# A change to a kernel

A Trainium2 kernel in raw Bass. Each change is traced through the code before it is run; then its result is given, and at the end why.

## The inputs

From the reference program:

~~~python
D_MODEL = 1024
BATCH = 1
SEQ = 2048
DEPTH = 1
MEM_LEN = 256
GLA_HEADS = 4
GLA_DK = D_MODEL // 16
GLA_DV = D_MODEL // 8
GLA_KW = GLA_HEADS * GLA_DK
GLA_WIDTH = GLA_HEADS * GLA_DV
GLA_GATE_RANK = 16
GLA_TAU = 16.0
GLA_CHUNK = 64
CONV_CH = D_MODEL // 4
CONV_WIDTH = 3
XA_HEADS = 4
XA_DH = D_MODEL // 16
XA_WIDTH = XA_HEADS * XA_DH
MIX_WIDTH = GLA_WIDTH + CONV_CH + XA_WIDTH
IN_SIZES = (GLA_KW, GLA_KW, GLA_WIDTH, GLA_WIDTH, GLA_GATE_RANK,
            CONV_CH, CONV_CH, CONV_CH, XA_WIDTH)
IN_COLS = sum(IN_SIZES)
D_FF = 4 * D_MODEL
LN_EPS = 1e-5
RMS_EPS = 1e-6
kernel_name = "hybrid_gla_shortconv_memxattn_deepnorm"
_drawn_inputs = setup_inputs
def setup_inputs(seed: int = 0) -> dict:
    key = jax.random.key(seed)
    ks = jax.random.split(key, 20)
    f32 = jnp.float32
    beta = (8.0 * DEPTH) ** -0.25
    def nrm(k, shape, scale):
        return jax.random.normal(k, shape, f32) * scale
    L = DEPTH
    return {
        "x": jax.random.normal(ks[0], (BATCH, SEQ, D_MODEL), f32),
        "mem": jax.random.normal(ks[1], (BATCH, MEM_LEN, D_MODEL), f32),
        "w_in": nrm(ks[2], (L, D_MODEL, IN_COLS), D_MODEL ** -0.5),
        "w_gate_up": nrm(ks[3], (L, GLA_GATE_RANK, GLA_KW), GLA_GATE_RANK ** -0.5),
        "b_gate": nrm(ks[4], (L, GLA_KW), 0.1),
        "conv_w": nrm(ks[5], (L, CONV_WIDTH, CONV_CH), CONV_WIDTH ** -0.5),
        "gla_norm_g": 1.0 + nrm(ks[6], (L, GLA_DV), 0.02),
        "w_mem_kv": nrm(ks[7], (L, D_MODEL, 2 * XA_WIDTH), D_MODEL ** -0.5),
        "w_out": nrm(ks[8], (L, MIX_WIDTH, D_MODEL), beta * MIX_WIDTH ** -0.5),
        "ln1_g": 1.0 + nrm(ks[9], (L, D_MODEL), 0.02),
        "ln1_b": nrm(ks[10], (L, D_MODEL), 0.02),
        "w_ff1": nrm(ks[11], (L, D_MODEL, D_FF), D_MODEL ** -0.5),
        "w_ff2": nrm(ks[12], (L, D_FF, D_MODEL), beta * D_FF ** -0.5),
        "ln2_g": 1.0 + nrm(ks[13], (L, D_MODEL), 0.02),
        "ln2_b": nrm(ks[14], (L, D_MODEL), 0.02),
    }
def setup_inputs(seed=0):
    import zlib
    import numpy as np
    out = dict(_drawn_inputs(seed))
    spreads = {}
    factors = {'b_gate': 6.1,
     'gla_norm_g': 22.899,
     'ln1_g': 2.734,
     'ln1_b': 2.766,
     'ln2_g': 7.522,
     'ln2_b': 7.883,
     'mem': 3.957,
     'w_mem_kv': 3.886}
    for name, (base, spread) in spreads.items():
        noise = np.random.default_rng([zlib.crc32(name.encode()), seed]).standard_normal(out[name].shape)
        drawn = base * np.exp(spread * noise) if base else spread * noise
        out[name] = __import__('jax').numpy.asarray(drawn.astype(out[name].dtype))
    for name, factor in factors.items():
        out[name] = (out[name] * factor).astype(out[name].dtype)
    return out
~~~

## The kernel

This version passes the check below. Parts that the changes do not touch are left out, as marked.

~~~python
from contextlib import ExitStack
import concourse.bass as bass
from concourse import mybir
F32 = mybir.dt.float32
F32R = mybir.dt.float32r
U8 = mybir.dt.uint8
ALU = mybir.AluOpType
ACT = mybir.ActivationFunctionType
AX_X = mybir.AxisListType.X
P = 128
BLK = 512
CH = 128
NCH = BLK // CH
LEVELS = [1, 2, 4, 8, 16, 32, 64]
DK, DV, HEADS = 64, 128, 4
RANK = 16
LN_EPS, RMS_EPS = 1e-5, 1e-6
ALPHA = 2.0 ** 0.25
TAU = 16.0
RAW = 2
RING = 4
J_OUT_A, J_XQ, J_Q, J_OUT_B, J_K, J_C0, J_H0, J_V = 0, 4, 6, 8, 12, 14, 15, 16
J_B0, J_G0, J_G1, J_C1, J_H1, J_B1, J_G2, J_G3 = range(20, 28)
GATE_TILE = [J_G0, J_G1, J_G2, J_G3]
SC_XT, SC_XA, SC_GLA, SC_USES = 0, 4, 12, 20
# ... lines 26 to 32 stand in the diff
Y_TILE = [6, 7, 4, 0, 1, 5, 2, 3]
class Shared:
    pass
def three_products(pe):
    def three(dst, a_hi, a_lo, b_hi, b_lo, first, last, onto=False):
        pe.matmul(dst, a_hi, b_lo, start=first, stop=False, skip_group_check=onto)
        pe.matmul(dst, a_lo, b_hi, start=False, stop=False, skip_group_check=onto)
        return pe.matmul(dst, a_hi, b_hi, start=False, stop=last, skip_group_check=onto)
    return three
def hybrid_layer(nc, x, mem, w_in, w_gate_up, b_gate, conv_w, gla_norm_g, w_mem_kv, w_out,
                 ln1_g, ln1_b, w_ff1, w_ff2, ln2_g, ln2_b, normed, out):
    S, D = x.shape[1], x.shape[2]
    KT = D // P
    NBLK = S // BLK
# ... lines 47 to 61 left out
    SLOT_COL = {J_Q: 0, J_Q + 1: 128, J_K: 256, J_K + 1: 384, J_XQ: COL_XQ, J_XQ + 1: COL_XQ + 128,
# ... lines 63 to 72 left out
    with ExitStack() as ctx:
        def sb(name, shape, dt=F32):
            return ctx.enter_context(nc.sbuf_tensor(name, shape, dt))
        def sem(name):
            return ctx.enter_context(nc.semaphore(name))
# ... lines 78 to 80 left out
        ident = sb("ident", [P, P])
# ... lines 82 to 93 left out
        with ExitStack() as expand:
            def expand_sb(name, shape, dt=F32):
                return expand.enter_context(nc.sbuf_tensor(name, shape, dt))
# ... lines 97 to 109 left out
            with ExitStack() as early:
                early.enter_context(nc.sbuf_tensor("x_lo_first", [P, 3, 7, 512], F32R))
# ... lines 112 to 116 left out
        with ExitStack() as contract:
            def contract_sb(name, shape, dt=F32):
                return contract.enter_context(nc.sbuf_tensor(name, shape, dt))
# ... lines 120 to 126 left out
        y_hi = sb("y_hi", [P, KT, BLK], F32R)
        y_lo = sb("y_lo", [P, KT, BLK], F32R)
        xT_hi = sb("xT_hi", [P, KT, BLK], F32R)
        xT_lo = sb("xT_lo", [P, KT, BLK], F32R)
        qT = sb("qT", [P, 2, BLK])
        kT = sb("kT", [P, 2, BLK])
        v_rows = sb("v_rows", [P, NCH, HEADS * DV])
        xqT = sb("xqT", [P, 2, BLK])
        u = sb("u", [P, 2, BLK + 2])
        gate = sb("gate", [P, 2, BLK])
        k_dec = sb("k_dec", [P, BLK])
        b_last = sb("b_last", [P, 2, NCH])
# ... lines 139 to 147 stand in the diff
        y_raw = sb("y_raw", [P, 2, BLK])
        xy_raw = sb("xy_raw", [P, 2, BLK])
        xp = sb("xp", [P, 4, M])
        xpT = sb("xpT", [P, 2, 4 * P])
        k_dec_rows = xp[:, 0:2, :].rearrange("p a (b n) -> p (a b) n", n=P)
        probs = xpT[:, 0, 0:2 * CH]
        mkT = sb("mkT", [P, 2, M])
        mv = sb("mv", [P, 2, 256])
        masks = sb("masks", [P, 6, 2 * 64], U8)
# ... lines 157 to 163 left out
        head_sum = few[:, 24:26]
# ... lines 165 to 171 left out
        sc_banks = ctx.enter_context(nc.psum_tensor("sc", [P, 2, 512], F32))
        sc = [sc_banks[:, i, :] for i in range(2)]
        ob = ctx.enter_context(nc.psum_tensor("ob", [P, 512], F32))
# ... lines 175 to 178 left out
        main_free = [sem(f"main_free{i}") for i in range(RING)]
        sc_done = [sem(f"sc_done{i}") for i in range(2)]
        sc_free = [sem(f"sc_free{i}") for i in range(2)]
        ob_done, ob_free = sem("ob_done"), sem("ob_free")
        aux_done, aux_free = sem("aux_done"), sem("aux_free")
        x_landed = [sem(f"x_landed{i}") for i in range(4)]
        res_landed = [sem(f"res_landed{i}") for i in range(4)]
        stored = [sem(f"stored{i}") for i in range(4)]
        mem_landed = [sem(f"mem_landed{i}") for i in range(2)]
        small_landed, const_done, const_step = sem("small_landed"), sem("const_done"), sem("const_step")
        xt_hi_done = sem("xt_hi_done")
        low_hi_done, low_split = sem("low_hi_done"), sem("low_split")
# ... lines 191 to 197 stand in the diff
        act_step, dve_step, xy_copied = sem("act_step"), sem("dve_step"), sem("xy_copied")
        ff.banks, ff.main_banks, ff.sc_banks = [sc[0], sc[1], ob, aux], main_banks, sc_banks
        ff.main, ff.xg_banks = main, [[sc[0], sc[1]], [ob, aux]]
        ff.col_landed = sem("col_landed")
        ff.x_piece_landed = [sem(f"x_piece_landed{i}") for i in range(2)]
        ff.xg_done, ff.x_evac, ff.x_sum = sem("xg_done"), sem("x_evac"), sem("x_sum")
        ff.x_hi_done, ff.x_lo_done = sem("x_hi_done"), sem("x_lo_done")
        ff.w1_landed = [sem(f"w1_landed{i}") for i in range(4)]
        ff.w_sum, ff.slot_used = sem("w_sum"), sem("slot_used")
        ff.sem, ff.raw, ff.w_hi, ff.w_lo, ff.ident, ff.eps_ln = sem, raw, w_hi, w_lo, ident, eps_ln
        ff.hi_done, ff.lo_done, ff.row_used = hi_done, lo_done, row_used
        ff.main_free, ff.main_done, ff.stored = main_free, main_done, stored
        ff.first_slot = 28 * NBLK + 4
        ff.h_dram = nc.dram_tensor("h_dram", (2, 7, 16, P, 512), F32, kind="Internal").ap()
        ff.t_dram = nc.dram_tensor("t_dram", (4, 16, P, 512), F32, kind="Internal").ap()
        ff.xop_dram = nc.dram_tensor("xop_dram", (P, 4, 7, 512), F32, kind="Internal").ap()
        block = ctx.enter_context(nc.Block())
        def mixer_blocks_over(eng):
            eng.wait_ge(lo_done, 28 * NBLK)
            eng.wait_ge(yhi_ready, 8 * NBLK)
            eng.wait_ge(y_ready, 8 * NBLK)
            eng.wait_ge(main_done, 28 * NBLK - 4)
            eng.wait_ge(aux_done, AUX_USES * NBLK)
        def slot_n(t, j):
            if isinstance(t, int) and t == 0 and j < 8:
                return j
            return 28 * t - 4 + j
        def turn(t, j):
            if isinstance(t, int) and t == 0 and j < 8:
                return j // 4
            return 7 * t - 1 + j // 4
        def raw_turn(t, j):
            if isinstance(t, int) and t == 0 and j < 8:
                return j // RAW
            return (4 // RAW) * (7 * t - 1) + j // RAW
        def following(t, j):
            if isinstance(t, int) and t == 0 and j < 8:
                return 0, j + 8
            return (t, j + 4) if j + 4 < 28 else (t + 1, j + 4 - 28)
        def level_view(tile, s):
            return tile.rearrange("p (n w) -> p n w", w=2 * s)
        class Steps:
            def __init__(self, eng, semaphore, base):
                self.eng, self.semaphore, self.base, self.count = eng, semaphore, base, 0
            def mark(self, ins):
                ins.then_inc(self.semaphore, 1)
                self.count += 1
            def settle(self):
                self.eng.wait_ge(self.semaphore, self.base + self.count)
        @block.sync
        def _(sp):
            def load(t, j, source):
# ... lines 250 to 252 left out
                dst = raw[:, j % RAW, :].rearrange("p (k n) -> p k n", k=shape[1])
                sp.dma_start(dst, source).then_inc(raw_landed[j % RAW], 16)
            for i in range(4):
                src = wkv_v[:, :, P * i:P * i + P] if i < 2 else wkv_v[:, 4 * (i - 2):4 * (i - 2) + 4, 256:512]
# ... lines 257 to 276 left out
        def _(pool):
            pool.memset(ident[:, :], 0.0).then_inc(const_step, 1)
            pool.dma_start(rows[:, 2, :], mem[0, 0:P, :]).then_inc(mem_landed[0], 16)
            pool.wait_ge(const_step, 1)
            pool.affine_select(out=ident[:, :], in_=ident[:, :], compare_op=ALU.not_equal, fill=1.0, base=0,
                               pattern=[[-1, P]], channel_multiplier=1).then_inc(const_done, 1)
# ... lines 283 to 287 left out
            pool.memset(eps_ln[:, :], LN_EPS).then_inc(const_done, 1)
            for dst, src in ((low_raw, win_v[:, :, COL_LOW:COL_LOW + RANK]),
# ... lines 290 to 293 left out
                with nc.allow_non_contiguous_dma(reason="a few short rows, once"):
                    pool.dma_start(dst, src).then_inc(small_landed, 16)
# ... lines 296 to 299 left out
            for dst, src in ((ff.g1_col, ln1_g), (ff.b1_col, ln1_b)):
                with nc.allow_non_contiguous_dma(reason="one value a partition, once"):
                    pool.dma_start(dst[:, :], src[0].rearrange("(k p) -> p k", p=P)).then_inc(ff.col_landed, 16)
            pool.memset(mask_f, 1.0).then_inc(const_step, 1)
            for m in range(2):
                pool.wait_ge(sc_done[0], m + 1)
                pool.wait_ge(sc_done[1], m + 1)
                pool.dma_start(rows[:, 2 + m, :], x_rows[P * (2 + m):P * (3 + m), :]).then_inc(x_landed[2 + m], 16)
            pool.wait_ge(const_step, 2)
            for l, s in enumerate(LEVELS[:6]):
# ... lines 310 to 313 left out
            for l, s in enumerate(LEVELS[:6]):
# ... lines 315 to 318 left out
            pool.tensor_copy(masks[:, :, 0:64], mask_f)
            pool.tensor_copy(masks[:, :, 64:128], mask_f).then_inc(const_done, 1)
            def load_rows(t, j, landed):
                pool.nop(nofuse=True)
                pool.dma_start(rows[:, j, :], x_rows[bass.ds(BLK * t + P * j, P), :]).then_inc(landed[j], 16)
            def transposed(t, j):
                pool.wait_ge(sc_done[0], SC_USES * t + 2 + SC_XT + j + 1)
                pool.wait_ge(sc_done[1], SC_USES * t + 2 + SC_XT + j + 1)
            def store_normed(t, j):
# ... lines 328 to 350 stand in the diff
                pool.nop(nofuse=True)
                pool.tensor_tensor(y_lo[:, Y_TILE[i], :], src, y_hi[:, Y_TILE[i], :].bitcast(F32), ALU.subtract
                                   ).then_inc(y_ready, 1)
# ... lines 354 to 370 stand in the diff
                    store_normed(t, j)
# ... lines 372 to 378 stand in the diff
                mixer_block(t, t + 1, x_landed)
            mixer_block(NBLK - 1, NBLK - 1, res_landed)
            mixer_blocks_over(pool)
            for j in range(4):
                pool.wait_ge(stored[j], 32)
            for q in range(8):
                if q >= 2:
                    pool.wait_ge(ff.xg_done, 2 * (q - 1) if q < 7 else 14)
# ... lines 387 to 392 left out
        def _(pe):
            three = three_products(pe)
            def transposes(u_sc, j):
                for b in range(2):
                    pe.wait_ge(sc_free[b], u_sc)
                    for k in range(4):
                        src = rows[:, j, P * (4 * b + k):P * (4 * b + k) + P]
                        ins = pe.transpose(sc[b][:, P * k:P * k + P], src, ident[:, :])
                    ins.then_inc(sc_done[b], 1)
            def column_quarter(t, j, q):
                if q == 0:
                    pe.wait_ge(lo_done, slot_n(t, j) + 1)
                    pe.wait_ge(main_free[j % 4], turn(t, j))
# ... lines 406 to 415 left out
            def row_piece(t, j0, i, c, a_hi, a_lo, kt0):
# ... lines 417 to 419 left out
                if i == 0:
                    pe.wait_ge(main_free[c], turn(t, j0))
                hi = w_hi[:, j % RING, :].rearrange("p (k n) -> p k n", k=2)
                lo = w_lo[:, j % RING, :].rearrange("p (k n) -> p k n", k=2)
                tok = slice(P * c, P * c + P)
                for k in range(2):
                    ins = three(main[c][:, :], a_hi[:, kt0 + k, tok], a_lo[:, kt0 + k, tok], hi[:, k, :],
# ... lines 427 to 429 left out
                elif c == 3:
                    ins.then_inc(row_used, 1)
            def output_piece(t, j0, i, c):
                if j0 == J_OUT_A and c == 0:
                    pe.wait_ge(y_ready, 8 * (t - 1) + K_READY[i])
                row_piece(t, j0, i, c, y_hi, y_lo, 2 * K_ORDER[i])
            def aux_turn(t, use):
                pe.wait_ge(aux_free, AUX_USES * t + use)
            def transpose_k(t, hp):
                pe.wait_ge(prep_ready, 2 * t + hp + 1)
                aux_turn(t, AUX_GLA + AUX_PAIR * hp)
                for c in range(NCH):
                    ins = pe.transpose(aux[:, P * c:P * c + P], k_dec[:, CH * c:CH * c + CH], ident[:, :])
                ins.then_inc(aux_done, 1)
            def score(t, hp, c):
# ... lines 445 to 454 stand in the diff
                        k_side = k_lev[:, l - 1, tok]
# ... lines 456 to 466 stand in the diff
                for e in range(2):
                    pe.wait_ge(sc_free[e], SC_USES * t + 2 + SC_GLA + 4 * hp + c + 1)
                pe.wait_ge(ob_free, OB_USES * t + OB_GLA + 4 * hp + c)
                aux_turn(t, AUX_GLA + AUX_PAIR * hp + 1 + c)
                if hp == 0:
                    pe.wait_ge(main_free[c], turn(t, J_V) + 1)
# ... lines 473 to 479 stand in the diff
                                start=True, stop=True)
                ins.then_inc(aux_done, 1)
            def mean_square(t, hp, e):
                aux_turn(t, AUX_GLA + AUX_PAIR * hp + 5 + e)
                pe.wait_ge(sq_ready, 4 * t + 2 * hp + e + 1)
                pe.matmul(aux[:, :], ones[:, :], rr[:, e, :], start=True, stop=True).then_inc(aux_done, 1)
            def xattn_score(t, j):
                if j == 0:
                    for i in range(2):
                        pe.wait_ge(main_free[i], turn(t, J_XQ) + 1)
                for e in range(2):
                    pe.wait_ge(sc_free[e], SC_USES * t + 2 + SC_XA + 2 * j)
                    for i in range(2):
                        ins = pe.matmul(sc[e][:, M * i:M * i + M], xqT[64 * e:64 * e + 64, i, P * j:P * j + P],
                                        mkT[64 * e:64 * e + 64, i, :], start=True, stop=True)
                    ins.then_inc(sc_done[e], 1)
            def xattn_transpose(t, j):
                pe.wait_ge(xp_ready, 4 * t + j + 1)
                for m in range(2):
                    pe.wait_ge(sc_free[m], SC_USES * t + 2 + SC_XA + 2 * j + 1)
                    for h in range(4):
                        ins = pe.transpose(sc[m][:, P * h:P * h + P], xp[:, h, P * m:P * m + P], ident[:, :])
                    ins.then_inc(sc_done[m], 1)
            def xattn_attend(t, j):
                pe.wait_ge(sc_free[0], SC_USES * t + 2 + SC_XA + 2 * j + 2)
                pe.wait_ge(sc_free[1], SC_USES * t + 2 + SC_XA + 2 * j + 2)
                pe.wait_ge(ob_free, OB_USES * t + OB_XA + j)
                for i in range(2):
                    for m in range(2):
                        ins = pe.matmul(ob[:, 2 * P * i:2 * P * i + 2 * P], mv[:, m, P * i:P * i + P],
                                        xpT[:, m, 2 * P * i:2 * P * i + 2 * P], start=(m == 0), stop=(m == 1))
                ins.then_inc(ob_done, 1)
            def mixer_block(t, with_out):
                def x_transposes(j):
                    pe.wait_ge(x_landed[j], 16 * (t + 1))
                    transposes(SC_USES * t + 2 + SC_XT + j, j)
# ... lines 516 to 520 left out
                pe.wait_ge(sc_free[0], SC_USES * t + 2 + 4)
                pe.wait_ge(sc_free[1], SC_USES * t + 2 + 4)
# ... lines 523 to 587 left out
            pe.wait_ge(const_done, 1)
# ... lines 589 to 591 left out
            pe.wait_ge(sc_free[0], 2)
            pe.wait_ge(sc_free[1], 2)
# ... lines 594 to 600 left out
            for i in range(2):
                pe.wait_ge(lo_done, 3 + i)
                for m in range(2):
                    for k in range(4):
                        tok = slice(P * m, P * m + P)
# ... lines 606 to 610 left out
            pe.wait_ge(const_done, 2)
# ... lines 612 to 615 left out
            pe.wait_ge(sc_free[0], SC_USES * NBLK + 2)
            pe.wait_ge(sc_free[1], SC_USES * NBLK + 2)
            pe.wait_ge(ob_free, OB_USES * NBLK)
            pe.wait_ge(aux_free, AUX_USES * NBLK)
            for piece in range(32):
                half, i, c = piece // 16, piece // 4 % 4, piece % 4
                if half == 0 and c == 0:
                    pe.wait_ge(y_ready, 8 * (NBLK - 1) + K_READY[i])
# ... lines 624 to 626 left out
        def reuse(eng, t, j):
# ... lines 628 to 635 left out
            if isinstance(t, int) and t == NBLK and p >= 4:
# ... lines 637 to 642 left out
        def _(act):
# ... lines 644 to 651 left out
            def xT_part(n, uses, b, j):
                act.wait_ge(sc_done[b], uses + 1)
                act.activation(xT_hi[:, 4 * b:4 * b + 4, P * j:P * j + P],
                               sc[b][:, :].rearrange("p (k n) -> p k n", k=4), ACT.Copy).then_inc(xt_hi_done, 1)
            def gate_in(t, i):
                if i < 2 and isinstance(t, int) and t == 0:
                    act.wait_ge(const_done, 3)
                    return
                if i in (2, 5):
                    j = J_H0 if i == 2 else J_H1
                    act.wait_ge(main_free[j % 4], turn(t, j) + 1)
                else:
                    act.wait_ge(yraw_ready, 6 * t + {0: -1, 1: 0, 3: 2, 4: 3}[i])
            def y_part(t, i):
                if i < 2:
                    if not (isinstance(t, int) and t == 0):
                        tile_done(t, J_OUT_B + 3)
                    src = xy_raw[:, i, :]
                    act.wait_ge(xy_copied, 4 * t + 4)
                    act.wait_ge(ob_free, OB_USES * t + OB_XA + 4)
                else:
                    act.wait_ge(yraw_ready, 6 * t + i - 2 + 1)
                    src = y_raw[:, i % 2, :]
                act.activation(y_hi[:, Y_TILE[i], :], src, ACT.Copy).then_inc(yhi_ready, 1)
            def gate_copy(t, h, steps):
                act.wait_ge(aux_done, AUX_USES * t + AUX_GATE + h + 1)
                act.activation(gate[:, h, :], aux[:, :], ACT.Identity, bias=gate_bias[:, h:h + 1]
                               ).then_inc(aux_free, 1)
                act.wait_ge(aux_free, AUX_USES * t + AUX_GATE + h + 1)
                act.wait_ge(on_ready, 4 * t)
                steps.mark(act.activation(rr[:, h, :], gate[:, h, :], ACT.Abs))
                steps.settle()
                steps.mark(act.activation(rr[:, h, :], rr[:, h, :], ACT.Exp, scale=-1.0))
                steps.settle()
# ... lines 686 to 692 stand in the diff
                    act.activation(view, view, ACT.Exp, scale=1.0 / TAU)
                act.activation(k_top[:, :, :], k_top[:, :, :], ACT.Exp, scale=1.0 / TAU)
                act.activation(k_dec[:, :], k_dec[:, :], ACT.Exp, scale=1.0 / TAU)
                if hp == 1:
                    act.wait_ge(ob_done, OB_USES * t + OB_GLA + 4)
                act.activation(q_dec[:, :], gate[:, hp, :], ACT.Exp, scale=1.0 / TAU)
                act.activation(decay_last[:, :], b_last[:, hp, :], ACT.Exp, scale=1.0 / TAU).then_inc(exp_ready, 1)
            def copy_k_dec(t, hp):
# ... lines 701 to 703 left out
            def copy_o(t, hp, c):
# ... lines 705 to 707 left out
                act.activation(oT[:, :, CH * c:CH * c + CH], ob[:, 0:2 * CH].rearrange("p (e n) -> p e n", e=2),
# ... lines 709 to 714 left out
            def inverse_rms(t, hp, e):
                use = AUX_USES * t + AUX_GLA + AUX_PAIR * hp + 5 + e
                act.wait_ge(aux_done, use + 1)
                act.activation(rr[:, e, :], aux[:, :], ACT.Ln, scale=1.0 / DV, bias=eps_rms[:, :]).then_inc(aux_free, 1)
                act.wait_ge(aux_free, use + 1)
                act.activation(rr[:, e, :], rr[:, e, :], ACT.Exp, scale=-0.5).then_inc(rms_ready, 1)
            def sigmoid(t, g, steps):
                tile_done(t, GATE_TILE[g])
                use = (1, 2, 4, 5)[g]
                gate_in(t, use)
                buf = gin[:, use % 2, :]
                steps.mark(act.activation(buf, main[GATE_TILE[g] % 4][:, :], ACT.Exp, scale=-1.0))
                steps.settle()
                steps.mark(act.activation(buf, buf, ACT.Ln, bias=ones[:, 0:1]))
                steps.settle()
                act.activation(buf, buf, ACT.Exp, scale=-1.0).then_inc(gin_ready, 1)
            def conv_c(t, ch):
# ... lines 732 to 734 left out
                act.activation(gin[:, ch, :], main[j % 4][:, :], ACT.Copy).then_inc(main_free[j % 4], 1)
            def copy_tile(t, j, dst, scale=1.0):
                tile_done(t, j)
                act.activation(dst, main[j % 4][:, :], ACT.Copy, scale=scale).then_inc(main_free[j % 4], 1)
            def normalise(t, c, steps):
                act.wait_ge(ln_stats, 4 * (t - 1) + c + 1)
                steps.mark(act.activation(rstd[:, c:c + 1], mvar[:, c, 1:2], ACT.Ln, bias=eps_ln[:, :]))
# ... lines 742 to 748 left out
            def mixer_block(t, with_out, steps):
# ... lines 750 to 759 left out
                act.wait_ge(y_ready, 8 * t)
# ... lines 761 to 767 left out
                for j in range(4):
                    act.wait_ge(xmax_ready, 4 * t + j + 1)
                    for e in range(2):
                        act.wait_ge(sc_done[e], SC_USES * t + 2 + SC_XA + 2 * j + 1)
# ... lines 772 to 775 left out
                        ins.then_inc(sc_free[e], 1)
                    act.wait_ge(sc_done[0], SC_USES * t + 2 + SC_XA + 2 * j + 2)
                    act.activation(xpT[:, 0, :], sc[0][:, :], ACT.Copy).then_inc(sc_free[0], 1)
# ... lines 779 to 789 left out
                    for e in range(2):
                        r = slice(64 * e, 64 * e + 64)
                        src = ob[r, :].rearrange("p (i e n) -> p i e n", i=2, e=2)[:, :, e, :]
# ... lines 793 to 863 left out
            for i in range(4):
                act.wait_ge(main_done, i + 1)
                if i < 2:
                    act.activation(mkT[:, i, :], main[i][:, 0:M], ACT.Copy).then_inc(main_free[i], 1)
                    split(0, 4 + i)
                else:
                    act.activation(mv[:, i - 2, :], main[i][:, 0:256], ACT.Copy).then_inc(main_free[i], 1)
            act.wait_ge(const_done, 2)
# ... lines 872 to 907 left out
        def _(dve):
# ... lines 909 to 916 left out
            def xT_part(n, b, j):
                dve.wait_ge(xt_hi_done, n + 1)
                dst = (slice(None), slice(4 * b, 4 * b + 4), slice(P * j, P * j + P))
                dve.tensor_tensor(xT_lo[dst], sc[b][:, :].rearrange("p (k n) -> p k n", k=4), xT_hi[dst].bitcast(F32),
                                  ALU.subtract).then_inc(sc_free[b], 1)
            def log_decays(t, hp, steps):
                dve.wait_ge(soft_ready, 2 * t + hp + 1)
                steps.mark(dve.scalar_tensor_tensor(out=gate[:, hp, :], in0=gate[:, hp, :], scalar=0.0,
                                                    in1=rr[:, hp, :], op0=ALU.min, op1=ALU.subtract))
                steps.settle()
                for c in range(NCH):
                    steps.mark(dve.tensor_tensor_scan(gate[:, hp, CH * c:CH * c + CH], ones[:, :],
                                                      gate[:, hp, CH * c:CH * c + CH], 0.0, ALU.mult, ALU.add))
                steps.settle()
                steps.mark(dve.tensor_copy(b_last[:, hp, :], gate[:, hp, CH - 1:BLK:CH]))
                steps.settle()
            def exponents_q(t, hp):
# ... lines 934 to 940 stand in the diff
                s = LEVELS[l]
                return k_top[:, :, :] if l == 6 else level_view(k_lev[:, l - 1, :], s)[:, :, 0:s]
            def exponents_k(t, hp):
                for l in range(1, 7):
                    s = LEVELS[l]
                    b = level_view(gate[:, hp, :], s)
                    ref = b[:, :, s - 1:s].to_broadcast([P, BLK // (2 * s), s])
                    dve.tensor_tensor(k_side(l), ref, b[:, :, 0:s], ALU.subtract)
                dve.tensor_tensor(k_dec[:, :].rearrange("p (c w) -> p c w", w=CH),
                                  b_last[:, hp, :].unsqueeze(2).to_broadcast([P, NCH, CH]),
                                  gate[:, hp, :].rearrange("p (c w) -> p c w", w=CH), ALU.subtract
                                  ).then_inc(expo_ready, 1)
            def decayed(t, hp):
                for j in (J_Q + hp, J_K + hp):
# ... lines 955 to 962 stand in the diff
                    dve.tensor_tensor(k_side(l), k_side(l), level_view(kT[:, hp, :], s)[:, :, 0:s], ALU.mult)
                dve.tensor_tensor(q_dec[:, :], q_dec[:, :], qT[:, hp, :], ALU.mult)
                dve.tensor_tensor(k_dec[:, :], k_dec[:, :], kT[:, hp, :], ALU.mult).then_inc(prep_ready, 1)
            def mask_scores(t, hp, c, steps):
                use = SC_USES * t + 2 + SC_GLA + 4 * hp + c + 1
                if isinstance(t, int) and t == 0 and hp == 0 and c == 0:
# ... lines 969 to 1001 stand in the diff
            def normalise_o(t, hp):
                for e in range(2):
                    dve.wait_ge(rms_ready, 4 * t + 2 * hp + e + 1)
                    dve.scalar_tensor_tensor(out=oT[:, e, :], in0=oT[:, e, :], scalar=rms_g[:, 0:1], in1=rr[:, e, :],
                                             op0=ALU.mult, op1=ALU.mult).then_inc(on_ready, 1)
            def silu(t, g):
                j, use = GATE_TILE[g], (1, 2, 4, 5)[g]
                buf = gin[:, use % 2, :]
                dve.wait_ge(gin_ready, 4 * t + g + 1)
                dve.tensor_tensor(buf, buf, main[j % 4][:, :], ALU.mult).then_inc(main_free[j % 4], 1)
            def y_place(t, i):
                dve.wait_ge(y_ready, 8 * t + max(i - 1, 2))
            def gated(t, g):
                j, use, i = GATE_TILE[g], (1, 2, 4, 5)[g], (3, 4, 6, 7)[g]
                dve.wait_ge(on_ready, 4 * t + g + 1)
                dve.wait_ge(main_free[j % 4], turn(t, j) + 1)
                y_place(t, i)
                dve.tensor_tensor(y_raw[:, i % 2, :], oT[:, g % 2, :], gin[:, use % 2, :], ALU.mult
                                  ).then_inc(yraw_ready, 1)
            def conv_input(t, ch, j, steps):
                steps.mark(dve.tensor_copy(u[:, ch, 0:2], u[:, ch, BLK:BLK + 2]))
                steps.settle()
                tile_done(t, j)
                c_tile = J_C0 if ch == 0 else J_C1
                dve.wait_ge(main_free[c_tile % 4], turn(t, c_tile) + 1)
                dve.tensor_tensor(u[:, ch, 2:BLK + 2], gin[:, ch, :], main[j % 4][:, :], ALU.mult
                                  ).then_inc(main_free[j % 4], 1)
            def conv(t, ch, j, steps):
                acc = y_raw[:, ch, :]
                h_tile = J_H0 if ch == 0 else J_H1
                dve.wait_ge(main_free[h_tile % 4], turn(t, h_tile) + 1)
                y_place(t, 2 + 3 * ch)
                steps.mark(dve.tensor_scalar(acc, u[:, ch, 0:BLK], taps[:, ch, 0:1], None, ALU.mult))
                for w in (1, 2):
                    steps.settle()
                    steps.mark(dve.scalar_tensor_tensor(out=acc, in0=u[:, ch, w:w + BLK], scalar=taps[:, ch, w:w + 1],
                                                        in1=acc, op0=ALU.mult, op1=ALU.add))
                steps.settle()
                tile_done(t, j)
                dve.tensor_tensor(acc, acc, main[j % 4][:, :], ALU.mult).then_inc(yraw_ready, 1)
                dve.wait_ge(yraw_ready, 6 * t + 3 * ch + 1)
                dve.tensor_copy(xmax[:, 0:1], main[j % 4][:, 0:1]).then_inc(main_free[j % 4], 1)
            def output_tile(t, j0, half, c):
# ... lines 1045 to 1047 left out
                dst = rows[:, c, 512 * half:512 * half + 512]
                dve.scalar_tensor_tensor(out=dst, in0=dst, scalar=ALPHA, in1=main[c][:, :],
                                         op0=ALU.mult, op1=ALU.add).then_inc(main_free[c], 1)
            def statistics(t, j0, c, steps):
                dve.wait_ge(main_free[c], turn(t, j0) + 1)
# ... lines 1053 to 1058 left out
                dve.tensor_scalar(nmean[:, c:c + 1], mvar[:, c, 0:1], -1.0, None, ALU.mult).then_inc(ln_stats, 1)
            def softmax_max(t, j, steps):
                for e in range(2):
                    dve.wait_ge(sc_done[e], SC_USES * t + 2 + SC_XA + 2 * j + 1)
# ... lines 1063 to 1065 left out
                dve.tensor_scalar(xnmax[:, :], xmax[:, :], -1.0, None, ALU.mult).then_inc(xmax_ready, 1)
            def softmax_norm(t, j, steps):
                for e in range(2):
                    dve.wait_ge(sc_free[e], SC_USES * t + 2 + SC_XA + 2 * j + 1)
# ... lines 1070 to 1074 left out
            def mixer_block(t, with_out, steps):
# ... lines 1076 to 1089 left out
                for j in range(4):
# ... lines 1091 to 1102 left out
                    dve.wait_ge(sc_done[1], SC_USES * t + 2 + SC_XA + 2 * j + 2)
                    dve.tensor_copy(xpT[:, 1, :], sc[1][:, :]).then_inc(sc_free[1], 1)
# ... lines 1105 to 1157 left out
                mask_scores(t, 1, 3, steps)
                conv(t, 1, J_B1, steps)
                update_state(t, 1, 3)
                next_split(t, J_B1)
                silu(t, 2)
                next_split(t, J_G2)
                normalise_o(t, 1)
                gated(t, 2)
# ... lines 1166 to 1174 stand in the diff
                    dve.memset(head_sum[64 * e:64 * e + 64, h:h + 1], float(e == h))
            split(0, 0)
            split(0, 1)
            for m in range(2):
                for b in range(2):
                    xT_part(2 * m + b, b, m)
            split(0, 2)
            split(0, 3)
# ... lines 1183 to 1187 left out
            dve.wait_ge(const_done, 2)
            steps = Steps(dve, dve_step, 0)
            mixer_block(0, False, steps)
            assert steps.count == DVE_STEPS_FIRST, steps.count
            for t in range(1, NBLK):
                steps = Steps(dve, dve_step, DVE_STEPS_FIRST + DVE_STEPS * (t - 1))
                mixer_block(t, True, steps)
                assert steps.count == DVE_STEPS, steps.count
            steps = Steps(dve, dve_step, DVE_STEPS_FIRST + DVE_STEPS * (NBLK - 1))
# ... lines 1197 to 1230 left out
HALF_CHUNKS, CHUNKS, PRODUCTS = 8, 16, 7
EXPAND_SLOTS = PRODUCTS * CHUNKS
X_OF = (0, 4, 5, 3, 1, 2, 6)
X_STEPS = 8
PIECE_USE = (0, 0, 1, 1, 2, 2, 3, 4)
# ... lines 1236 to 1246 left out
def load_x_piece(eng, ff, normed, q, half, at):
    dst = ff.x_piece_of[at][:, :].rearrange("p (k a j n) -> p k a j n", k=2, a=2, j=2)
    quarter, kt = q % 2, q // 2 % 4
    for k in range(2):
        t0 = 1024 * half + 512 * k + 256 * quarter
        for j in range(2):
            src = normed[t0:t0 + 256, 512 * j + P * kt:512 * j + P * kt + P].rearrange("(a p) n -> p a n", p=P)
            eng.dma_start(dst[:, k, :, j, :], src).then_inc(ff.x_piece_landed[at], 16)
def x_transposes(pe, ff, q):
    at = piece_set(q)
    banks = ff.xg_banks[q % 2] if q < X_STEPS else ff.xg_banks[1]
    use = PIECE_USE[q] if q < X_STEPS else q - 3
    src = ff.x_piece_of[at][:, :].rearrange("p (t j n) -> p t j n", t=4, j=2)
    pe.wait_ge(ff.x_piece_landed[at], 64 * (use + 1))
# ... lines 1261 to 1268 left out
def x_evacuate(act, ff, q):
    at, kt = piece_set(q), q // 2 % 4
# ... lines 1271 to 1276 left out
    for j in range(2):
        act.wait_ge(ff.xg_done, 2 * q + j + 1)
        act.activation(ops[:, 512 * j:512 * j + 512], banks[j][:, :], ACT.Identity,
                       scale=ff.g1_col[:, 4 * j + kt:4 * j + kt + 1], bias=ff.b1_col[:, 4 * j + kt:4 * j + kt + 1]
# ... lines 1281 to 1291 left out
def x_parts(ff, q):
    kt, tok = q // 2, slice(256 * (q % 2), 256 * (q % 2) + 256)
# ... lines 1294 to 1314 left out
    elif o in (0, 5, 6):
# ... lines 1316 to 1351 left out
def feed_forward(nc, block, ff, w1_v, w2_rows, normed, out_rows, ln1_g, ln1_b, ln2_g, ln2_b, HALF, NT):
    sem, acc = ff.sem, ff.acc
# ... lines 1354 to 1384 left out
        at, o = (slice(2 * (r % 2), 2 * (r % 2) + 2), X_OF[r // 2])
# ... lines 1386 to 1394 left out
    def _(sp):
        def store(chunk, p):
            dst = ff.h_dram[chunk // HALF_CHUNKS, p, 2 * (chunk % HALF_CHUNKS):2 * (chunk % HALF_CHUNKS) + 2, :, :]
            sp.dma_start(dst.rearrange("f p n -> p f n"), h_tile[p][:, :, :]).then_inc(h_stored[p], 16)
        def load(hf, p, k):
# ... lines 1400 to 1404 left out
            dst, landed = ff.w_raw[s % 4], ff.fb_landed[s % 4]
            sp.dma_start(dst[:, 0:512], ff.h_dram[hf, p, k, :, :]).then_inc(landed, 16)
            row = 512 * (k // 2) + P * (k % 2)
            if p in (1, 2, 4, 6):
# ... lines 1409 to 1411 left out
                src = ff.t_dram[t, k, :, :]
            else:
                j, d = {0: (0, 0), 3: (1, 1), 5: (1, 0)}[p]
                src = w2_rows[row + 256 * j:row + 256 * j + P, 512 * d:512 * d + 512]
            sp.dma_start(dst[:, 512:1024], src).then_inc(landed, 16)
# ... lines 1417 to 1462 left out
    def _(pool):
        for chunk in range(HALF_CHUNKS):
# ... lines 1465 to 1468 left out
            kt, tok = chunk // 2, slice(256 * (chunk % 2), 256 * (chunk % 2) + 256)
# ... lines 1470 to 1502 left out
        for dst, src in ((g1_row, ln1_g), (b1_row, ln1_b), (g2_row, ln2_g), (b2_row, ln2_b)):
            pool.dma_start(dst[:, :], src.to_broadcast([P, dst.shape[1]])).then_inc(row_landed, 16)
# ... lines 1505 to 1509 left out
        for row in (g1_row, b1_row):
            pool.tensor_scalar(row[:, :], row[:, :], ALPHA, None, ALU.mult).then_inc(row_scaled, 1)
# ... lines 1512 to 1521 left out
        def finish(hf, c):
            n = NT * hf + c + 1
            pool.wait_ge(ln_out, n)
            pool.tensor_tensor(acc[hf][:, c, :], acc[hf][:, c, :], g2_row[:, :], ALU.mult).then_inc(scale_step, 1)
# ... lines 1526 to 1539 left out
    def _(pe):
        three = three_products(pe)
        def expand(chunk):
            a, b = pairs[chunk % 2], pairs[1 - chunk % 2]
            for o in range(PRODUCTS):
# ... lines 1545 to 1554 left out
                elif o == 1 and chunk == 0:
                    pe.wait_ge(ff.main_free[0], FIRST // 4)
                    pe.wait_ge(ff.main_free[1], FIRST // 4)
# ... lines 1558 to 1576 left out
        def piece(hf, p, k, t):
            n = FIRST + EXPAND_SLOTS + CONTRACT_SLOTS * hf + KF * p + k
            bank = groups[(hf + p) % 2 if p < 6 else hf][t]
            tok = slice(P * t, P * t + P)
# ... lines 1581 to 1583 left out
        def contract(hf, p):
            if hf == 0 and p == 0:
                pe.wait_ge(z_done, 3 * CHUNKS)
            elif hf == 0 and p == 1:
                pe.wait_ge(z21_read, CHUNKS)
                pe.wait_ge(ff.main_free[2], FIRST // 4)
                pe.wait_ge(ff.main_free[3], FIRST // 4)
# ... lines 1591 to 1610 left out
    def _(act):
        def snapshot(chunk, i, src):
# ... lines 1613 to 1619 left out
            act.activation(tile[:, :, :], src[:, :, :], ACT.Copy).then_inc(snap_done, 1)
# ... lines 1621 to 1630 left out
        def normalise(hf, c):
# ... lines 1632 to 1634 left out
            act.activation(rstd[:, c:c + 1], rstd[:, c:c + 1], ACT.Exp, scale=-0.5).then_inc(ln_step, 1)
# ... lines 1636 to 1695 left out
    def _(dve):
        def statistics(hf, c, n):
# ... lines 1698 to 1703 left out
            dve.tensor_scalar(nmean[:, c:c + 1], mvar[:, c, 0:1], -1.0, None, ALU.mult).then_inc(ln_stats, 1)
        def completed(chunk, i, src, tile):
            dve.wait_ge(slot_used, PRODUCTS * chunk + 4 + i)
            dve.wait_ge(snap_done, 3 * chunk + 3)
            dve.tensor_tensor(tile[:, :, :], src[:, :, :], tile[:, :, :], ALU.add).then_inc(z_done, 1)
# ... lines 1709 to 1720 left out
        def add(hf, p, t):
            c, d, dst = acc_tile(hf, p, t)
# ... lines 1723 to 1726 left out
            dve.tensor_tensor(dst, dst, bank[:, :], ALU.add).then_inc(fo_free, 1)
# ... lines 1728 to 1788 left out
        for i, c in enumerate(range(TAIL, NT)):
            dve.wait_ge(ln_out, NT + c + 1)
            dve.tensor_tensor(acc[1][:, c, :], acc[1][:, c, :], g2_row[:, :], ALU.mult).then_inc(tail_step, 1)
# ... lines 1792 to 1807 left out
    B, S, D = inputs["x"].shape
# ... lines 1809 to 1813 left out
~~~

## The check

Each version is built for the chip and then run in the instruction-level simulator with its race detector on. The run must end, and the outputs must be finite and agree with the reference within bounds. A version can fail by a data race, a semaphore race, a deadlock, NaN or inf, wrong values, a read of memory that it has not written, or a refusal by the build. The simulator fills memory that was never written with NaN and refuses most reads of bytes that still belong to an earlier tile. The race detector takes semaphore waits and drains, with what follows from them, as order. Queue order serves between TensorE's matmuls and transposes, except in the row-tile case below; on another engine it does not order a compute instruction's write after an earlier compute instruction's read, whatever the distance. It also counts as data races, when nothing orders them, two engines on one PSUM bank and 32-partition quadrant, reads included; two matmuls from different row tiles of one tiling mode into one bank and quadrant; and two Pool instructions in which different Q7 cores both read or both write the same 16 partitions, the cores being counted from each operand's start partition. A wait on an engine's compute instruction covers its earlier compute instructions. Most reads of SBUF or PSUM bytes last written under another tensor's name are refused, padding included.

## Change 1, to the kernel above

~~~diff
--- before.py
+++ after.py
@@ -26,7 +26,7 @@
 OB_XA, OB_GLA, OB_USES = 0, 4, 12
 AUX_LOW, AUX_GATE, AUX_GLA, AUX_PAIR, AUX_USES = 0, 1, 3, 7, 17
 ACT_STEPS_FIRST, ACT_STEPS = 12, 24
-DVE_STEPS_FIRST, DVE_STEPS = 88, 100
+DVE_STEPS_FIRST, DVE_STEPS = 96, 108
 K_ORDER = [3, 0, 2, 1]
 K_READY = [2, 5, 6, 8]
 ROWS_USED_B = 34
@@ -139,9 +139,9 @@
         decay_last = sb("decay_last", [P, NCH])
         k_lev = sb("k_lev", [P, 5, BLK])
         k_top = sb("k_top", [P, NCH, 64])
-        q_lev = sb("q_lev", [P, 7, 2, BLK // 2])
+        q_lev = sb("q_lev", [P, 7, BLK // 2])
         q_dec = sb("q_dec", [P, BLK])
-        state = sb("state", [P, 2, 2, DV])
+        state = sb("state", [P, 2, DV])
         oT = sb("oT", [P, 2, BLK])
         rr = sb("rr", [P, 2, BLK])
         gin = sb("gin", [P, 2, BLK])
@@ -191,7 +191,6 @@
         ln_stats, ln_rstd, ln_out = sem("ln_stats"), sem("ln_rstd"), sem("ln_out")
         soft_ready = sem("soft_ready")
         expo_ready, exp_ready, prep_ready = sem("expo_ready"), sem("exp_ready"), sem("prep_ready")
-        high_step, high_ready = sem("high_step"), sem("high_ready")
         sq_ready, rms_ready, on_ready = sem("sq_ready"), sem("rms_ready"), sem("on_ready")
         gin_ready, yraw_ready, yhi_ready, y_ready = sem("gin_ready"), sem("yraw_ready"), sem("yhi_ready"), sem("y_ready")
         xmax_ready, xp_ready = sem("xmax_ready"), sem("xp_ready")
@@ -328,23 +327,6 @@
                 pool.wait_ge(ln_out, 4 * (t - 1) + j + 1)
                 pool.nop(nofuse=True)
                 pool.dma_start(normed[bass.ds(BLK * (t - 1) + P * j, P), :], rows[:, j, :]).then_inc(stored[j], 16)
-            def decayed_high(t, hp):
-                if isinstance(t, int) and t == 0 and hp == 0:
-                    pool.wait_ge(const_done, 3)
-                else:
-                    pool.wait_ge(y_ready, 8 * t + 2 * hp)
-                pool.wait_ge(main_free[(J_Q + hp) % 4], turn(t, J_Q + hp) + 1)
-                pool.wait_ge(exp_ready, 4 * t + 2 * hp + 1)
-                pool.nop(nofuse=True)
-                r = slice(64, P)
-                for l, s in enumerate(LEVELS):
-                    pool.tensor_tensor(q_lev[r, l, 1, :].rearrange("p (n w) -> p n w", w=s),
-                                       q_lev[r, l, 0, :].rearrange("p (n w) -> p n w", w=s),
-                                       level_view(qT[r, hp, :], s)[:, :, s:2 * s], ALU.mult).then_inc(high_step, 1)
-                pool.wait_ge(high_step, 14 * t + 7 * hp + 7)
-                pool.nop(nofuse=True)
-                pool.memset(q_lev[r, :, 0, :], 0.0).then_inc(high_ready, 1)
-                pool.wait_ge(high_ready, 2 * t + hp + 1)
             def y_low(t, i):
                 src = xy_raw[:, i, :] if i < 2 else y_raw[:, i % 2, :]
                 pool.wait_ge(yhi_ready, 8 * t + i + 1)
@@ -354,17 +336,15 @@
             for j in range(4):
                 transposed(0, j)
                 load_rows(1, j, x_landed)
-            decayed_high(0, 0)
+            pool.wait_ge(const_done, 3)
             y_low(0, 0)
             y_low(0, 1)
-            decayed_high(0, 1)
             for i in range(2, 8):
                 y_low(0, i)
             def mixer_block(t, next_t, landed):
                 for j in range(4):
                     transposed(t, j)
                     load_rows(t - 1, j, res_landed)
-                decayed_high(t, 0)
                 y_low(t, 0)
                 y_low(t, 1)
                 for j in range(4):
@@ -372,7 +352,6 @@
                 for j in range(4):
                     pool.wait_ge(stored[j], 16 * t)
                     load_rows(next_t, j, landed)
-                decayed_high(t, 1)
                 for i in range(2, 8):
                     y_low(t, i)
             for t in range(1, NBLK - 1):
@@ -445,10 +424,9 @@
                 tok = slice(CH * c, CH * c + CH)
                 if c == 0:
                     pe.wait_ge(prep_ready, 2 * t + hp + 1)
-                    pe.wait_ge(high_ready, 2 * t + hp + 1)
+                for e in range(2):
+                    pe.wait_ge(sc_free[e], SC_USES * t + 2 + SC_GLA + 4 * hp + c)
                 for l in range(7):
-                    if l % 4 == 0:
-                        pe.wait_ge(sc_free[l // 4], SC_USES * t + 2 + SC_GLA + 4 * hp + c)
                     if l == 0:
                         k_side = kT[:, hp, tok]
                     elif l < 6:
@@ -456,11 +434,13 @@
                     else:
                         k_side = k_top[:, c, :]
                     rows_out = P if l < 6 else 64
-                    ins = pe.matmul(sc[l // 4][0:rows_out, P * (l % 4):P * (l % 4) + P], k_side,
-                                    q_lev[:, l, :, 64 * c:64 * c + 64], start=True, stop=True)
-                    if l == 3:
-                        ins.then_inc(sc_done[0], 1)
-                pe.matmul(sc[1][:, 384:386], gate[:, hp, tok], head_sum[:, :], start=True, stop=True
+                    for e in range(2):
+                        head = slice(64 * e, 64 * e + 64)
+                        ins = pe.matmul(sc[e][0:rows_out, 64 * l:64 * l + 64], k_side[head, :],
+                                        q_lev[head, l, 64 * c:64 * c + 64], start=True, stop=True)
+                        if l == 6 and e == 0:
+                            ins.then_inc(sc_done[0], 1)
+                pe.matmul(sc[1][:, 448:450], gate[:, hp, tok], head_sum[:, :], start=True, stop=True
                           ).then_inc(sc_done[1], 1)
             def attend(t, hp, c):
                 tok = slice(CH * c, CH * c + CH)
@@ -473,7 +453,8 @@
                 for e in range(2):
                     vh = v_rows[:, c, DV * (2 * hp + e):DV * (2 * hp + e) + DV]
                     pe.matmul(ob[:, DV * e:DV * e + CH], vh, probs[:, CH * e:CH * e + CH], start=True, stop=False)
-                    ins = pe.matmul(ob[:, DV * e:DV * e + CH], state[:, hp, e, :], q_dec[:, tok],
+                    head = slice(64 * e, 64 * e + 64)
+                    ins = pe.matmul(ob[:, DV * e:DV * e + CH], state[head, hp, :], q_dec[head, tok],
                                     start=False, stop=True)
                 ins.then_inc(ob_done, 1)
                 ins = pe.matmul(aux[:, 0:2 * DV], k_dec_rows[:, c, :], v_rows[:, c, 2 * DV * hp:2 * DV * hp + 2 * DV],
@@ -686,7 +667,7 @@
                 act.activation(rr[:, h, :], rr[:, h, :], ACT.Ln, bias=ones[:, 0:1]).then_inc(soft_ready, 1)
             def exponentials(t, hp):
                 act.wait_ge(expo_ready, 4 * t + 2 * hp + 1)
-                act.activation(q_lev[:, :, 0, :], q_lev[:, :, 0, :], ACT.Exp, scale=1.0 / TAU).then_inc(exp_ready, 1)
+                act.activation(q_lev[:, :, :], q_lev[:, :, :], ACT.Exp, scale=1.0 / TAU).then_inc(exp_ready, 1)
                 act.wait_ge(expo_ready, 4 * t + 2 * hp + 2)
                 for l in range(1, 6):
                     view = level_view(k_lev[:, l - 1, :], LEVELS[l])[:, :, 0:LEVELS[l]]
@@ -934,7 +915,7 @@
                 for l, s in enumerate(LEVELS):
                     b = level_view(gate[:, hp, :], s)
                     ref = b[:, :, s - 1:s].to_broadcast([P, BLK // (2 * s), s])
-                    ins = dve.tensor_tensor(q_lev[:, l, 0, :].rearrange("p (n w) -> p n w", w=s), b[:, :, s:2 * s], ref,
+                    ins = dve.tensor_tensor(q_lev[:, l, :].rearrange("p (n w) -> p n w", w=s), b[:, :, s:2 * s], ref,
                                             ALU.subtract)
                 ins.then_inc(expo_ready, 1)
             def k_side(l):
@@ -955,8 +936,8 @@
                     dve.wait_ge(main_free[j % 4], turn(t, j) + 1)
                 dve.wait_ge(exp_ready, 4 * t + 2 * hp + 1)
                 for l, s in enumerate(LEVELS):
-                    dst = q_lev[0:64, l, 0, :].rearrange("p (n w) -> p n w", w=s)
-                    dve.tensor_tensor(dst, dst, level_view(qT[0:64, hp, :], s)[:, :, s:2 * s], ALU.mult)
+                    dst = q_lev[:, l, :].rearrange("p (n w) -> p n w", w=s)
+                    dve.tensor_tensor(dst, dst, level_view(qT[:, hp, :], s)[:, :, s:2 * s], ALU.mult)
                 dve.wait_ge(exp_ready, 4 * t + 2 * hp + 2)
                 dve.tensor_tensor(gate[:, hp, :], qT[:, hp, :], kT[:, hp, :], ALU.mult)
                 for l, s in enumerate(LEVELS[1:], 1):
@@ -969,33 +950,27 @@
                     dve.wait_ge(const_done, 3)
                 dve.wait_ge(sc_done[1], use)
                 for e in range(2):
-                    steps.mark(dve.tensor_scalar(probs[:, CH * e:CH * e + CH], ident[:, :], sc[1][:, 384 + e:385 + e],
+                    steps.mark(dve.tensor_scalar(probs[:, CH * e:CH * e + CH], ident[:, :], sc[1][:, 448 + e:449 + e],
                                                  None, ALU.mult))
                 steps.settle()
-                steps.mark(dve.tensor_copy(level_view(probs[0:64, :], 64)[:, :, 64:128],
-                                           sc[1][0:64, 256:384].rearrange("p (e n) -> p e n", e=2)))
                 dve.wait_ge(sc_done[0], use)
+                steps.mark(dve.tensor_copy(level_view(probs[0:64, :], 64)[:, :, 64:128], sc_banks[0:64, :, 384:448]))
                 for l, s in enumerate(LEVELS[:6]):
-                    if l == 4:
-                        dve.wait_ge(sc_free[0], use)
-                    else:
-                        steps.settle()
+                    steps.settle()
                     dve.nop(nofuse=True)
-                    ins = dve.copy_predicated(level_view(probs, s)[:, :, s:2 * s],
-                                              masks[:, l, :].rearrange("p (n w) -> p n w", w=s),
-                                              sc[l // 4][:, P * (l % 4):P * (l % 4) + P].rearrange(
-                                                  "p (n w) -> p n w", w=s))
-                    if l == 3:
-                        ins.then_inc(sc_free[0], 1)
-                    elif l == 5:
-                        ins.then_inc(sc_free[1], 1)
-                    else:
-                        steps.mark(ins)
+                    dst = probs.rearrange("p (e n w) -> p e n w", e=2, w=2 * s)[:, :, :, s:2 * s]
+                    mask = masks[:, l, :].rearrange("p (e n w) -> p e n w", e=2, w=s)
+                    src = sc_banks[:, :, 64 * l:64 * l + 64].rearrange("p e (n w) -> p e n w", w=s)
+                    if l < 5:
+                        steps.mark(dve.copy_predicated(dst, mask, src))
+                        continue
+                    for e in range(2):
+                        dve.copy_predicated(dst[:, e], mask[:, e], src[:, e]).then_inc(sc_free[e], 1)
             def update_state(t, hp, c):
                 dve.wait_ge(aux_done, AUX_USES * t + AUX_GLA + AUX_PAIR * hp + 1 + c + 1)
                 for e in range(2):
                     r = slice(64 * e, 64 * e + 64)
-                    ins = dve.scalar_tensor_tensor(out=state[r, hp, e, :], in0=state[r, hp, e, :],
+                    ins = dve.scalar_tensor_tensor(out=state[r, hp, :], in0=state[r, hp, :],
                                                    scalar=decay_last[r, c:c + 1], in1=aux[r, DV * e:DV * e + DV],
                                                    op0=ALU.mult, op1=ALU.add)
                 ins.then_inc(aux_free, 1)
@@ -1166,9 +1141,8 @@
                 silu(t, 3)
                 gated(t, 3)
                 next_split(t, J_G3)
-            dve.memset(q_lev[:, :, 1, :], 0.0)
             dve.memset(k_lev[:, :, :], 0.0)
-            dve.memset(state[:, :, :, :], 0.0)
+            dve.memset(state[:, :, :], 0.0)
             dve.memset(u[:, :, :], 0.0)
             for e in range(2):
                 for h in range(2):
~~~

### Trace

1. Hunks in order.
 - DVE_STEPS goes 88→96 and 100→108.
 - `q_lev` becomes [P,7,256] and `state` becomes [P,2,128]. `high_step` and `high_ready` go.
 - Pool loses `decayed_high` and its calls; a bare `const_done` wait of 3 stays.
 - `score`: both `sc_free` waits come first. Head e uses partitions 64e:64e+64 and writes bank sc[e] at 64*l. The head sums go to sc[1] columns 448:450.
 - `attend`: the state matmul contracts 64 partitions into `ob`.
 - ACT: Exp covers the whole smaller `q_lev`.
 - DVE: `exponents_q` and `decayed` cover 128 partitions, `mask_scores` reads both banks in one instruction, `update_state` is reindexed, and the memset of the zero half goes.

2. Step counts. The old `mask_scores` marked 2 tensor_scalar, 1 tensor_copy and l = 0, 1, 2, 4, which is 7. The new one marks 2 + 1 + l = 0..4, which is 8. Eight calls a block (hp 0..1, c 0..3) add 8: 88+8=96 and 100+8=108. Both asserts keep their balance.

3. Values of the scores. Before, head e came from full K=128 with the other head's half of `q_lev` zero. Now `k_side[head, :]` and `q_lev[head, l, ...]` contract only that head's 64 partitions, so the sum is the same. For l=0, `kT` supplies [64,128] and the output is [128,64]. For l=3 the output is at 192:256, and for l=6 `k_top[:, c, :]` gives [64,64] into 384:448 of partitions 0:64. The sums begin at 448, so nothing overlaps in the 512-column bank. Each matmul has start and stop, so a later clearing of bits in the bank hurts no open group.

4. Do two row tiles meet in one score bank? For e=0 the rows are 0:64 and the bank is sc[0]; for e=1 they are 64:128 and sc[1]. At every l the pair goes to different banks. The last matmul into sc[1] has K=128, which is another tiling mode, and it follows on the queue. The Trainium skill's tensor engine page has matmuls finishing in program order. The `sc_done[1]` increment on that last matmul therefore covers all 14 score matmuls, and `sc_done[0]` comes on l=6, e=0, the last writer of sc[0].

5. Bank use by DVE. `dve.wait_ge(sc_done[1], use)` precedes the tensor_scalars, and `sc_done[0]` is waited for before `sc_banks[0:64, :, 384:448]`. Instructions for l=0..4 read both banks. Then l=5, e=0 increments `sc_free[0]` and e=1 increments `sc_free[1]`. After the first increment DVE still reads sc[1] only. PE enters the next score only after both frees reach `SC_USES*t+2+SC_GLA+4*hp+c`. For hp=0, c=0, t=0 that is 2+12=14; for c=3 it is 17. One increment per bank per chunk keeps the series. No bank is written while read.

6. Same-engine order on `probs`. The diagonal writes settle, then the tensor_copy is marked. The loop settles at l=0 before the first predicated copy and at every later l, l=5 included. The two l=5 copies write disjoint head halves: columns 0:128 and 128:256. The next chunk's diagonal write follows `sc_done[1]` of the next use, whose matmuls waited for both frees. The removed `sc_free[0]` wait at l=4 stood for the l=3 copy, which is now marked and settled.

7. Shapes and legality. At s=1, dst is [P,2,64,1] with head step 128 and step 2; mask is [P,2,64,1]; src is [P,2,64,1] with head step 512. At s=16 all are [P,2,4,16]. At s=32, `dst[:, e]` is [P,2,32], as are mask and src. Three free dimensions fit the 3-D patterns of the Vector engine's three-tensor layout. Only src is in PSUM, one tensor input, and a Vector read across two banks is allowed on trn2. The level-6 copy is [64,2,64] on both sides.

8. Removed Pool work. Its waits were `const_done` 3, `y_ready` 8t+2hp, `main_free` of Q, `exp_ready` and `high_step`/`high_ready`. DVE's `decayed` waits `main_free` of Q and K and `exp_ready` 4t+2hp+1 itself, and now multiplies all 128 partitions. PE's `prep_ready` comes from a later DVE instruction than these products, so it covers the upper half too. No wait on `high_ready` survives in the printed lines.

9. Does Pool's `y_low` need the lost waits? `y_low(t,0)` waits `yhi_ready` 8t+1. ACT gives that only after `tile_done(t, J_OUT_B + 3)` for t>0, when PE has read the previous `y_lo`, and PE had waited for `y_ready` first. That chain orders the overwrite. At t=0 the printed `const_done` 3 wait remains, so mask preparation is finished. `load_rows` keeps its `transposed` and `stored` waits.

10. Uninitialised bytes. `exponents_q` writes all 7×256 columns of `q_lev` on all partitions before ACT reads them, so the dropped memset served only the removed half. `state[:, :, :]` is still zeroed whole. `update_state` takes rows 64e with aux columns 128e, and PE reads the same rows.

11. `attend` on bank `ob`, for one chunk: (a) K=128, v×probs into 0:128; (b) rows 0:64, state into 0:128; (c) K=128 into 128:256 with start; (d) rows 64:128 into 128:256. Are (b) and (d) two row tiles of one mode in one bank and quadrant with no semaphore? They are. Between them stands (c), which occupies all row groups in another mode. Queue order serves (b) to (c) and (c) to (d), so (d) follows (b) by way of (c). The start of (c) clears bits after (b) has added, and (b)'s group is closed. From (d) to the next chunk's (b), `ob_free` intervenes. This closes if order through (c) is accepted; a purely pairwise rule would report it.

12. WAR on `state` and `q_lev`. DVE's update waits `aux_done` from a full matmul after (d), and the next `attend` waits `aux_free`. `q_lev` rewriting for the next pair relies on call order in omitted lines, with the same readers as before less Pool.

13. Space shrinks by 7168+1024 bytes per partition, moving later tensors down 8 KiB. How these lie against the feed-forward tensors is in omitted lines, so nothing can be concluded there.

14. Weighing. No certain fault appears. Counts, layout, settles and initial writes agree. The riskiest new access is (d) into `ob` after (b), closed by the full-array `pe.matmul(ob[:, DV * e:DV * e + CH], vh, ...)` between them. The forecast is a pass, with a data race on `ob` as the leading alternative.

Verdict before the run: it passes the check (chance of passing: 66 in 100).

### Result

The version failed with a data race.

~~~text
PsumBankConflict: PSUM bank conflict (core 0): PE WRITE(ob) and the earlier PE WRITE(ob) both use PSUM bank 6, partitions 0-31, and nothing orders them: the earlier instruction is PE instruction #535 and engine PE is only synchronized with PE instructions through #515. PSUM collision: two Tensor Engine matmuls from different row tiles (stationary operands at SBUF partitions 0 and 64, tiling mode 64x128) write the same PSUM bank quadrant (partitions 0-127 and 0-127) without ordering. The PE array runs different row tiles of one tiling mode concurrently; on trn2 this is NRT error 1004 (PSUM_COLLISION) at 4 or more fp32 columns per matmul and silently wrong sums at 1-2 columns.
Prior Instruction I-1269 :  PE Matmult out=[dt.float32@ob_set:[[512, 128], [1, 128]]] in=[dt.float32@q_dec_set:[[512, 64], [1, 128]], dt.float32@state_set:[[256, 64], [1, 128]]] start_tensor_calc=False stop_tensor_calc=True tile_size=(64, 128) tile_position=(0, 0) 
Current Instruction I-1271 :  PE Matmult out=[dt.float32@ob_set+128:[[512, 128], [1, 128]]] in=[dt.float32@q_dec_set+32768:[[512, 64], [1, 128]], dt.float32@state_set+16384:[[256, 64], [1, 128]]] start_tensor_calc=False stop_tensor_calc=True tile_size=(64, 128) tile_position=(64, 0)  update:S[ob_done]++1
~~~

## Why change 1 failed

Another version passed the same check. Against the failing version:

~~~diff
--- before.py
+++ after.py
@@ -141,7 +141,7 @@
         k_top = sb("k_top", [P, NCH, 64])
         q_lev = sb("q_lev", [P, 7, BLK // 2])
         q_dec = sb("q_dec", [P, BLK])
-        state = sb("state", [P, 2, DV])
+        state = sb("state", [P, 2, 2, DV])
         oT = sb("oT", [P, 2, BLK])
         rr = sb("rr", [P, 2, BLK])
         gin = sb("gin", [P, 2, BLK])
@@ -453,8 +453,7 @@
                 for e in range(2):
                     vh = v_rows[:, c, DV * (2 * hp + e):DV * (2 * hp + e) + DV]
                     pe.matmul(ob[:, DV * e:DV * e + CH], vh, probs[:, CH * e:CH * e + CH], start=True, stop=False)
-                    head = slice(64 * e, 64 * e + 64)
-                    ins = pe.matmul(ob[:, DV * e:DV * e + CH], state[head, hp, :], q_dec[head, tok],
+                    ins = pe.matmul(ob[:, DV * e:DV * e + CH], state[:, hp, e, :], q_dec[:, tok],
                                     start=False, stop=True)
                 ins.then_inc(ob_done, 1)
                 ins = pe.matmul(aux[:, 0:2 * DV], k_dec_rows[:, c, :], v_rows[:, c, 2 * DV * hp:2 * DV * hp + 2 * DV],
@@ -970,7 +969,7 @@
                 dve.wait_ge(aux_done, AUX_USES * t + AUX_GLA + AUX_PAIR * hp + 1 + c + 1)
                 for e in range(2):
                     r = slice(64 * e, 64 * e + 64)
-                    ins = dve.scalar_tensor_tensor(out=state[r, hp, :], in0=state[r, hp, :],
+                    ins = dve.scalar_tensor_tensor(out=state[r, hp, e, :], in0=state[r, hp, e, :],
                                                    scalar=decay_last[r, c:c + 1], in1=aux[r, DV * e:DV * e + DV],
                                                    op0=ALU.mult, op1=ALU.add)
                 ins.then_inc(aux_free, 1)
@@ -1142,7 +1141,7 @@
                 gated(t, 3)
                 next_split(t, J_G3)
             dve.memset(k_lev[:, :, :], 0.0)
-            dve.memset(state[:, :, :], 0.0)
+            dve.memset(state[:, :, :, :], 0.0)
             dve.memset(u[:, :, :], 0.0)
             for e in range(2):
                 for h in range(2):
~~~

The fault is in `attend`. The change makes the state product contract one head's 64 partitions: `state[head, hp, :]`, `q_dec[head, tok]`. For e=0 that matmul is row tile (0, 0) of mode 64x128, for e=1 row tile (64, 0), and both write `ob`, bank 6, all four quadrants: columns 0:128 and 128:256. The message names the pair, I-1269 and I-1271, with PE synchronized only through #515 while the earlier one is #535. Between them stands only the K=128 product `vh` by `probs`, on the same queue with no semaphore.

The deciding rule is in the check's text and the message: queue order does not serve between two matmuls from different row tiles of one tiling mode that write the same bank and quadrant. The Trainium skill's PSUM page gives the same rule for the chip: different row tiles may not access one bank at once, and software must synchronize them.

The repair's `state[:, hp, e, :]` with `q_dec[:, tok]` contracts all 128 partitions again, so no two row tiles write `ob`; the row tiles in `score` stay, each head in its own bank. `state` regains its e axis, and the full `memset` with per-head updates keeps the other head's half zero, so the sum stays right. That cures it.

On a chip, the page measured error 1004 for unordered row tiles at 4 or more columns; here there are 128. Whether the full-array matmul between them keeps the two apart is not run, and no page settles it.

The trace in hindsight. Step 11 found the exact pair, (b) and (d), and then closed it with "Queue order serves (b) to (c) and (c) to (d), so (d) follows (b) by way of (c)". The transitive step was assumed. The check's text excepts row tiles of one tiling mode in one bank and quadrant from queue order, and between `state[head, hp, :]` for e=0 and for e=1 the code prints no wait. The step even noted that a pairwise rule would report it, yet the forecast relied on the other reading.

Step 4 leans on the tensor page's statement that matmuls finish in program order; that supports completion, but it does not separate concurrent row tiles in one bank. Its own bank result holds: head e always goes to `sc[e]`, and the passing version keeps this.

Step 13's saving is right. `q_lev` loses 7·256·4 = 7168 bytes a partition, but `state` goes from 512 to 256 values, 1024 bytes, so the total is 8192, and it bears on nothing here. The step counts, 96 and 108, were right too.

To carry over. When a change cuts a matmul's contraction to 64 partitions per head, list the PSUM bank of each row tile: two row tiles of one mode in one bank and quadrant need a semaphore wait or an explicit drain between them, and a full-array matmul queued between them did not count as one for this check.
